# A change to a kernel

A Trainium2 kernel in Tile. Each change is traced through the code before it is run; then its result is given, and at the end why.

## The inputs

From the reference program:

~~~python
D_MODEL = 1024
BATCH = 1
SEQ = 256
DEPTH = 1
GRID_W = 64
CTX_LEN = 256
W_CONV = 1024
CONV_K = 31
W_LRU = 1024
LRU_HEADS = 8
LRU_HEAD_DIM = W_LRU // LRU_HEADS
LRU_CONV_K = 4
LRU_C = 8.0
N_GROUPS = 4
EXPERTS_PER_GROUP = 4
N_EXPERTS = N_GROUPS * EXPERTS_PER_GROUP
TOP_K_IN_GROUP = 2
D_EXPERT = 512
EPS = 1e-6
SPLITS = (W_CONV, 2 * W_CONV, 2 * W_CONV + W_LRU, 2 * W_CONV + 2 * W_LRU, 2 * W_CONV + 2 * W_LRU + D_MODEL)
REC0 = 2 * W_CONV + W_LRU
REC1 = 2 * W_CONV + 2 * W_LRU
IN_COLS = 2 * W_CONV + 2 * W_LRU + 2 * D_MODEL
kernel_name = "hybrid_conformer_rglru_hmoe_prefix_block"
~~~

The reference program's inputs, by name, type and shape:

~~~text
x: float32 [1, 256, 1024]
c: float32 [1, 1024]
ctx: float32 [1, 256, 1024]
c_ctx: float32 [1024]
w_ada: float32 [1, 1024, 6144]
b_ada: float32 [1, 6144]
g_mix: float32 [1, 1024]
w_in: float32 [1, 1024, 6144]
b_in: float32 [1, 6144]
conv_w: float32 [1, 31, 1024]
conv_b: float32 [1, 1024]
ln_g: float32 [1, 1024]
ln_b: float32 [1, 1024]
w_pa: float32 [1, 1024, 1024]
lru_conv_w: float32 [1, 4, 1024]
lru_conv_b: float32 [1, 1024]
w_r_f: float32 [1, 8, 128, 128]
b_r_f: float32 [1, 8, 128]
w_i_f: float32 [1, 8, 128, 128]
b_i_f: float32 [1, 8, 128]
lam_f: float32 [1, 1024]
w_r_b: float32 [1, 8, 128, 128]
b_r_b: float32 [1, 8, 128]
w_i_b: float32 [1, 8, 128, 128]
b_i_b: float32 [1, 8, 128]
lam_b: float32 [1, 1024]
w_pb: float32 [1, 1024, 1024]
w_o: float32 [1, 1024, 1024]
g_ffn: float32 [1, 1024]
w_grp: float32 [1, 1024, 4]
b_grp: float32 [1, 4]
w_er: float32 [1, 1024, 16]
b_er: float32 [1, 16]
w_gate: float32 [1, 16, 1024, 512]
w_up: float32 [1, 16, 1024, 512]
w_down: float32 [1, 16, 512, 1024]
g_final: float32 [1024]
~~~

## The kernel

This version passes the check below. Parts that the changes do not touch are left out, as marked.

~~~python
from contextlib import ExitStack
import concourse.bass as bass
import concourse.tile as tile
from concourse import mybir
from concourse._compat import with_exitstack
F32 = mybir.dt.float32
F32R = mybir.dt.float32r
BF = mybir.dt.bfloat16
I32 = mybir.dt.int32
AF = mybir.ActivationFunctionType
ALU = mybir.AluOpType
AX = mybir.AxisListType
PSUM = bass.MemoryType.PSUM
D = 1024
N = 256
NEXP = 16
FE = 512
EPS = 1e-6
XR0 = 3072
CAP = 64
STATIC = (8, 9, 10, 11)
NB = 15
NT = 8
# ... lines 24 to 38 stand in the diff
@with_exitstack
def hybrid_block(ctx: ExitStack, tc: tile.TileContext, a, out):
    nc = tc.nc
    in_order = [True]
    def io(ins):
        if in_order[0]:
            tc.keep_in_program_order(ins)
        return ins
    V, P, S, T = nc.vector, nc.gpsimd, nc.scalar, nc.tensor
    dma, dma2, dma3 = nc.sync.dma_start, nc.scalar.dma_start, nc.gpsimd.dma_start
    def keep_order(engines, since=0):
        for e in engines:
            before = None
            for ins in nc.cur_bb.bb.instructions[since:]:
                if ins.engine == e.engine:
                    if before is not None:
                        tc.add_manual_dep(ins, before, mybir.DependencyInfo(mybir.DependencyClass.NoSync,
                                                                            mybir.DependencyReason.DATA),
                                          reason="program order")
                    before = ins.name
    def pool(stack, name, side="left", **kw):
        return stack.enter_context(tc.tile_pool(name=name, bufs=1, side=side, **kw))
    cp = pool(ctx, "const")
    bp = pool(ctx, "big")
    wp = pool(ctx, "weights")
    front = ctx.enter_context(ExitStack())
    fp = pool(front, "front")
    ps = ctx.enter_context(tc.tile_pool(name="ps", bufs=1, space=PSUM))
    def big(shape, dt, name):
        return bp.tile(list(shape), dt, name=name, tag="b8", bufs=NB)
    def half(shape, dt=F32, name="t1"):
        return cp.tile(list(shape), dt, name=name, tag="t1", bufs=NS)
    def tmp(shape, dt=F32, name="t2"):
        return cp.tile(list(shape), dt, name=name, tag="t2", bufs=NT)
    def bank(tag, bufs, shape=(128, 512), dt=F32):
        return ps.tile(list(shape), dt, name=tag, tag=tag, bufs=bufs)
    def accum(i):
        return bank(("acca", "accb")[i % 2], 2)
    def misc(shape=(128, 512), dt=F32):
        return bank("misc", 2, shape, dt)
    def side_bank(shape=(128, 512)):
        return bank("side", 2, shape)
    def raw_tile(shape):
        return wp.tile(list(shape), F32, name="raw", tag="raw", bufs=NR)
    def bcast_rows(ap, n):
        return bass.AP(tensor=ap.tensor, offset=ap.offset, ap=[[0, 128], [1, n]])
# ... lines 85 to 89 left out
    io(dma(cc[:, :, 0], a["c"][0].rearrange("(p k) -> p k", k=8)))
    io(dma2(cc[:, :, 1], a["c_ctx"].rearrange("(p k) -> p k", k=8)))
    xin = big([128, 2, D], F32, "xin")
    xv = a["x"][0].rearrange("(b p) d -> p b d", p=128)
    io(dma(xin, xv))
    wada = a["w_ada"][0].rearrange("(p k) c -> p k c", k=8)
    jp = tmp([128, 128], I32, name="jp")
    io(P.iota(jp, pattern=[[1, 128]], base=0, channel_multiplier=-1))
    slots0 = cp.tile([128, 129], F32, name="slots0")
    io(P.iota(slots0, pattern=[[1, 129]], base=0, channel_multiplier=0,
# ... lines 100 to 102 left out
    io(V.tensor_scalar(ident, jp, 0.0, None, op0=ALU.is_equal))
    utri = cp.tile([128, 128], BF, name="utri")
    io(V.tensor_scalar(utri, jp, 0.0, None, op0=ALU.is_gt))
# ... lines 106 to 111 left out
    io(V.memset(inv, 1.0 / D))
# ... lines 113 to 121 left out
    io(S.activation(th, cc, AF.Tanh, scale=0.5))
    sc = fp.tile([128, 8, 32], F32, name="sc")
    io(V.memset(sc, 0.0))
    io(V.scalar_tensor_tensor(th, th, 1.0, cc, op0=ALU.add, op1=ALU.mult))
    io(V.tensor_scalar(sc[:, :, 0:2], th, 0.5, None, op0=ALU.mult))
    adas = tc.dram_tile([2, 4, 512], F32, name="adas")
    ada_w, ada_sum = {}, {}
    def ada_load(n):
        g, k = n // 8 + 1, n % 8
        ada_w[n] = raw_tile([128, 2048])
        dma(ada_w[n], wada[:, k, 2048 * g:2048 * g + 2048])
    def ada_step(n):
        g, k = n // 8, n % 8
        if k == 0:
            ada_sum[g] = misc()
        for j in range(4):
            T.matmul(ada_sum[g][32 * j:32 * j + 32, :], sc[:, k], ada_w[n][:, 512 * j:512 * j + 512],
                     start=(k == 0), stop=(k == 7))
    def ada_store(g):
        arow = tmp([128, 512], name="arow")
        S.activation(arow, ada_sum[g], AF.Copy)
        dma(adas[g], arow.rearrange("(j r) c -> j r c", r=32)[:, 0, :])
    win = a["w_in"][0]
    win_k = win.rearrange("(k p) c -> p k c", p=128)
    wsc, wraw = {}, {}
    rows = big([128, 2, D], F32, "rows")
    VI, NV, small_loads = {}, 0, []
    brows = tmp([12, 512], name="brows")
    rows3 = rows[0:3, 1]
# ... lines 151 to 157 stand in the diff
                     ("brf", a["b_r_f"].rearrange("l h d -> l (h d)")),
                     ("bif", a["b_i_f"].rearrange("l h d -> l (h d)")),
                     ("brb", a["b_r_b"].rearrange("l h d -> l (h d)")),
                     ("bib", a["b_i_b"].rearrange("l h d -> l (h d)"))):
        n = ap.shape[0]
        VI[name] = NV
        small_loads.append((rows[NV:NV + n, 0], ap))
        NV += n
    def some_small(n):
        for dst, src in small_loads[:n]:
            io(dma(dst, src))
        del small_loads[:n]
    def wload(src):
        raw = raw_tile((128, 4, 512))
        io(dma(raw, src))
        return raw
    for s4, c0 in enumerate((1024, 0, 1024, 0)):
        for i in range(2):
            wsc[s4, i] = big([128, 8, 256], F32, "wsc")
            io(dma(wsc[s4, i], wada[:, :, 1024 * i + 256 * s4:1024 * i + 256 * s4 + 256]))
            some_small(2 + 2 * (s4 > 0))
        wraw[c0, s4 // 2] = wload(win_k[:, 4 * (s4 // 2):4 * (s4 // 2) + 4, c0:c0 + 512])
        some_small(2)
    def wload(src):
        raw = raw_tile((128, 4, 512))
        io(dma(raw, src))
        return raw
    MAGIC = 0x5F3759DF
    def rsqrt(m, shape, alloc, e=V):
        y = alloc(shape, "rsy")
        t = alloc(shape, "rst")
        h = alloc(shape, "rsh")
        io(e.tensor_scalar(y.bitcast(I32), m.bitcast(I32), 1, None, op0=ALU.logical_shift_right))
        io(e.tensor_scalar(y.bitcast(I32), y.bitcast(I32), -1, MAGIC, op0=ALU.mult, op1=ALU.add))
        io(e.tensor_scalar(h, m, -0.5, None, op0=ALU.mult))
        n = shape[1]
        for _ in range(3):
            if n == 2:
                for b in range(n):
                    bs = slice(b, b + 1)
                    io(e.scalar_tensor_tensor(t[:, bs], y[:, bs], h[:, bs], y[:, bs], op0=ALU.mult, op1=ALU.mult))
                for b in range(n):
                    bs = slice(b, b + 1)
# ... lines 201 to 208 left out
        io(V.tensor_scalar(m, ssq, EPS, None, op0=ALU.add))
        return rsqrt(m, [128, 2], lambda s, n: cp.tile(s, F32, name=name + n))
    xnT = [big([128, 4, 512], F32, f"xnT{i}") for i in range(2)]
    def norm_scaled(si, src):
        xn = big([128, 2, D], F32, "xn")
        ssq = cp.tile([128, 2], F32, name=f"ssq{si}")
        for b in range(2):
            io(S.activation(xn[:, b], src[:, b], AF.Square, scale=1.0 / 32.0, accum_out=ssq[:, b:b + 1]))
        rs = row_rstd(ssq, f"rm{si}")
        for b in range(2):
            io(S.activation(xn[:, b], src[:, b], AF.Copy, scale=rs[:, b:b + 1]))
        return xn
    def norm_turned(si, xn):
        for b in range(2):
            for h in range(2):
                pt = bank("side" if si == 0 and b else "misc", 2, (128, 4, 128))
                for q in range(4):
                    t = 4 * h + q
                    io(T.transpose(pt[:, q, :], xn[:, b, 128 * t:128 * t + 128], ident))
                c0 = 256 * si + 128 * b
                io(V.tensor_copy(xnT[h][:, :, c0:c0 + 128], pt))
    xn_x = norm_scaled(1, xin)
    hxh, hxl = [], []
    for i in range(2):
        hxh.append(big([128, 4, 512], F32R, f"hxh{i}"))
        hxl.append(big([128, 4, 512], F32R, f"hxl{i}"))
    v3 = fp.tile([128, 8, 3], F32, name="v3")
    mod = fp.tile([128, 2, 2, 8], F32, name="mod")
    gsc = fp.tile([128, 2, 8], F32, name="gsc")
    def modulate(rr, c0, ts):
        hxs = {}
        for t in ts:
            hxs[t] = tmp([128, 256], name="hxt")
            io(V.tensor_scalar(hxs[t], xnT[t // 4][:, t % 4, c0:c0 + 256], gsc[:, rr, t:t + 1], mod[:, 0, rr, t:t + 1],
                               op0=ALU.mult, op1=ALU.add))
# ... lines 244 to 250 stand in the diff
            for k in range(8):
                r = 64 * (k % 2) + 32 * i
                io(T.matmul(pm[r:r + 32, :], sc[:, k], wsc[s4, i][:, k], start=(k < 2), stop=(k > 5)))
        arow = tmp([128, 256], name="arow")
        io(S.copy(arow, pm))
        return arow
    def modulation(s4, arow):
        pa = side_bank((128, 2, 2, 2))
        ts = slice(2 * s4, 2 * s4 + 2)
        for q in range(2):
            io(T.matmul(pa[:, q].rearrange("p i r -> p (i r)"), arow[:, 128 * q:128 * q + 128], rsel,
                        start=True, stop=True))
        io(V.tensor_tensor(mod[:, :, :, ts], pa.rearrange("p q i r -> p i r q"),
                        v3[:, ts, 1:3].rearrange("p q i -> p i q")[:, :, None].to_broadcast([128, 2, 2, 2]), op=ALU.add))
# ... lines 265 to 279 stand in the diff
    def mms(ops, start, stop, w=1):
        first, final = {}, {}
        n = [(i, pr) for i in range(len(ops)) for pr in ((0, 0), (0, 1) if w == 0 else (1, 0))] + \
            [(i, (1, 0) if w == 0 else (0, 1)) for i in range(len(ops))]
        for j, (i, pr) in enumerate(n):
            first.setdefault(id(ops[i][0]), j)
            final[id(ops[i][0])] = j
        for j, (i, pr) in enumerate(n):
            o, l, r = ops[i]
            ins = io(T.matmul(o, l[pr[0]], r[pr[1]], start=start and first[id(o)] == j,
                              stop=stop and final[id(o)] == j))
        return ins
    last = [None]
    def add_bias(o, i, stop=False):
        io(T.matmul(o, bsel[:, i:i + 1].to_broadcast([44, 128]), bhl, start=True, stop=stop))
    def project(act, w, c0, split=False):
        wv = w.rearrange("(k p) c -> p k c", p=128)
        o = [accum(0), accum(1)]
        for h in range(2):
            w = wsplit(wload(wv[:, 4 * h:4 * h + 4, c0:c0 + 512]))
            for bs in ((0,), (1,)) if split and h else ((0, 1),):
                for q in range(2):
                    last[0] = mms([(o[b], [x(4 * h + k, b) for x in act], w[k])
                                   for k in (2 * q, 2 * q + 1) for b in bs],
                                  start=(h + q == 0), stop=(h + q == 2))
        return o
    hx = [lambda kk, b, x=x: x[kk // 4][:, kk % 4, 256 + 128 * b:384 + 128 * b] for x in (hxh, hxl)]
    def cm(t):
        return lambda kk, b: t[:, kk, 128 * b:128 * b + 128]
    def to_cm(src, alt=False):
        pt = bank("side" if alt else "misc", 2, (128, 4, 128))
# ... lines 311 to 317 stand in the diff
        for b in range(2):
            io(S.activation(ts[b], og[c0][b], AF.Tanh, scale=0.5))
        return ts
    def glu_mul(ts, c0):
        for b in range(2):
# ... lines 323 to 341 stand in the diff
    def glu_product(c0, s4):
        mms([(og[c0][b], [x(2 * s4 + k, b) for x in hx], wglu[c0, s4][k]) for k in range(2) for b in range(2)],
            start=False, stop=(s4 == 3))
    wglu = {}
    cols = (1536, XR0, 512, XR0 + 512, 2048, 2560, 5120, 5632, 4096, 4608)
    wraws, wparts, outs = {}, {}, og
    def fetch(n):
        if n < 2 * len(cols):
            h, c0 = n % 2, cols[n // 2]
            wraws[n] = wload(win_k[:, 4 * h:4 * h + 4, c0:c0 + 512])
    def cast(n, q):
        if n < 2 * len(cols):
            wparts[n, q] = wsplit_half(wraws[n], q)
    def product(n, q):
        h, c0 = n % 2, cols[n // 2]
        turned_ = XR0 <= c0 < XR0 + D
        if h + q == 0:
            outs[c0] = [accum(t) for t in range(4 if turned_ else 2)]
            if not turned_:
                for b in range(2):
                    add_bias(outs[c0][b], c0 // 512)
        o, w = outs[c0], wparts[n, q]
        if turned_:
            last[0] = mms([(o[t], [x[:, 128 * t:128 * t + 128] for x in w[k]],
                            (hxh[h][:, 2 * q + k], hxl[h][:, 2 * q + k])) for k in range(2) for t in range(4)],
# ... lines 367 to 371 left out
    for _ in range(WARM0):
        T.matmul(warm[:, 0:128], ident, ident, start=True, stop=True)
    pms = modulation_sums(0)
    pv = side_bank((128, 8, 3))
    for t in range(8):
        io(T.transpose(pv[:, t], rows3[:, 128 * t:128 * t + 128], ident[0:3, 0:3]))
    io(V.tensor_copy(v3, pv))
    io(V.tensor_copy(bhl[0:12, :], brows))
    io(V.tensor_tensor(bhl[32:44, :], brows, bhl[0:12, :].bitcast(F32), op=ALU.subtract))
# ... lines 381 to 401 left out
    ct = big([128, 2, D], F32, "ct")
    dma(ct, a["ctx"][0].rearrange("(b p) d -> p b d", p=128))
    fetch(1)
    modulation(3, pms)
    pv = side_bank((128, 8, 64))
    for t in range(8):
        T.transpose(pv[:, t, 0:NV], rows[0:NV, 0, 128 * t:128 * t + 128], ident[0:NV, 0:NV])
    vt = fp.tile([128, 8, NV], F32, name="vt")
    S.activation(vt, pv[:, :, 0:NV], AF.Copy)
    def vec(name, t, off=0):
        i = VI[name] + off
        return vt[:, t, i:i + 1]
# ... lines 414 to 416 left out
    def constants():
# ... lines 418 to 420 left out
        yield
        V.scalar_tensor_tensor(ab, mx, 2.0, lam, op0=ALU.mult, op1=ALU.add)
        yield
        V.tensor_scalar(ab, ab, 87.0, None, op0=ALU.min)
        yield
        V.memset(sx, 1.0)
        yield
        V.memset(ng, 0.0)
        yield
        for j in range(6, -1, -1):
            st_ = float(2 ** j)
            V.tensor_scalar(gt, ab, st_ * LN2_HI, None, op0=ALU.is_ge)
            yield
            V.scalar_tensor_tensor(ab, gt, -st_ * LN2_HI, ab, op0=ALU.mult, op1=ALU.add)
            yield
            V.scalar_tensor_tensor(ng, gt, st_, ng, op0=ALU.mult, op1=ALU.add)
            yield
            V.tensor_scalar(gt, gt, 2.0 ** -st_ - 1.0, 1.0, op0=ALU.mult, op1=ALU.add)
            yield
            V.tensor_tensor(sx, sx, gt, op=ALU.mult)
            yield
        V.scalar_tensor_tensor(ab, ng, LN2_HI - LN2, ab, op0=ALU.mult, op1=ALU.add)
        yield
        V.tensor_scalar(ee, ab, -1.0 / 10, 1.0, op0=ALU.mult, op1=ALU.add)
        yield
        for j in range(9, 0, -1):
            V.tensor_tensor(ee, ee, ab, op=ALU.mult)
            yield
            V.tensor_scalar(ee, ee, -1.0 / j, 1.0, op0=ALU.mult, op1=ALU.add)
            yield
        V.tensor_tensor(ee, ee, sx, op=ALU.mult)
        yield
        V.tensor_scalar(zz, ee, 2.0, None, op0=ALU.add)
        yield
        V.reciprocal(zz, zz)
        yield
        V.tensor_tensor(zz, zz, ee, op=ALU.mult)
        yield
        V.tensor_tensor(z2, zz, zz, op=ALU.mult)
        yield
        V.tensor_scalar(pol, z2, 1.0 / 17.0, 1.0 / 15.0, op0=ALU.mult, op1=ALU.add)
        yield
        for cf in (13, 11, 9, 7, 5, 3, 1):
            V.tensor_tensor(pol, pol, z2, op=ALU.mult)
            yield
            V.tensor_scalar(pol, pol, 1.0 / cf, None, op0=ALU.add)
            yield
        V.tensor_tensor(pol, pol, zz, op=ALU.mult)
        yield
        V.scalar_tensor_tensor(pol, pol, 2.0, mx, op0=ALU.mult, op1=ALU.add)
        yield
        V.tensor_scalar(n8, pol, -8.0, None, op0=ALU.mult)
        yield
        V.tensor_scalar(p4, pol, 4.0, None, op0=ALU.mult)
        yield
        V.tensor_scalar(lnh, vt[:, :, VI["ln_g"]:VI["ln_g"] + 2], 0.5, None, op0=ALU.mult)
        yield
    consts = constants()
# ... lines 479 to 491 left out
    PAT = "b" * (sum(L0) + sum(L1)) + "r" * NR + "wwww" + "b" * L2
    groups = [("s", 0, 2), ("s", 2, 2)] + [("d", r, 4 if r == 8 else 2) for r in RANKS]
    chunks = []
    for g, (_, _, ne) in enumerate(groups):
        for key, kk in ((0, 8), (1, 8), (2, 4)):
            for h in range(2):
                for i in range(ne):
                    chunks.append((g, key, i, h, kk))
# ... lines 500 to 502 left out
    def chunk_tile(m):
        nxt[1] += 1
        kind = PAT[(nxt[1] - 1) % len(PAT)]
        if kind == "b":
            return big([128, m, 2048 // m], F32, "ew")
        tag, bufs = {"r": ("raw", NR), "w": ("ws", 4)}[kind]
        return wp.tile([128, m, 2048 // m], F32, name="ew", tag=tag, bufs=bufs)
    def load_chunk(p, key, i, h, kk, idx=None):
        m = kk // 2
        t = wt[p, key, i, h] = chunk_tile(m)
        if idx is None:
            src = wex[key][STATIC[groups[p][1] + i]].rearrange("(p k) c -> p k c", k=kk)
            return dma(t, src[:, m * h:m * h + m, :])
        return P.indirect_dma_start(out=t.rearrange("p k c -> p (k c)"), out_offset=None,
                                    in_=wex[key].rearrange("e (r k) c -> (e r) (k c)", k=m),
                                    in_offset=bass.IndirectOffsetOnAxis(ap=idx[:, i, h:h + 1], axis=0))
    def next_items():
# ... lines 520 to 522 left out
        for i in range(2):
# ... lines 524 to 532 left out
            for src, dst in ((posl, pd), (w16, wd)):
                V.tensor_tensor(q, src, sb, op=ALU.mult)
# ... lines 535 to 540 left out
    def load(n, event=None):
        for c in chunks[nxt[0]:nxt[0] + n]:
            kind, r, ne = groups[c[0]]
            ins = load_chunk(*c, idx=None if kind == "s" else idxd[:, r:r + ne])
# ... lines 545 to 547 left out
    yc = big([128, 8, 256], F32, "yc")
    yl = big([128, 8, 256], F32, "yl")
    gT = big([128, 8, 256], F32, "gT")
    wrec = [[a["w_r_f"][0], a["w_i_f"][0]], [a["w_r_b"][0], a["w_i_b"][0]]]
    gws, xrs, xcs, las, lts = {}, {}, {}, {}, {}
    def gate_weights(g):
        gws[g] = big([128, 2, 2, 4, 128], F32, "gw")
        for d in range(2):
            for m in range(2):
                dma(gws[g][:, d, m], wrec[d][m][4 * g:4 * g + 4].rearrange("h i j -> i h j"))
    def branch_in(g):
        o = outs[XR0 + 512 * g]
        xrs[g] = [tmp([128, 2, 256], name="xr") for _ in range(4)]
        for t in range(4):
            S.activation(xrs[g][t].rearrange("p s n -> p (s n)"), o[t], AF.Identity, bias=vec("bxr", 4 * g + t))
    def branch_conv(g):
        xc = xcs[g] = big([128, 4, 2, 256], F32, "xc")
        for t in range(4):
            ct_ = 4 * g + t
            xr = xrs[g][t]
            S.activation(xc[:, t], xr, AF.Identity, scale=vec("lcw", ct_, 2), bias=vec("lcb", ct_))
            for j, (o0, o1) in ((0, (2, 256)), (1, (1, 256)), (3, (0, 255))):
                xo = xc[:, t, :, o0:o1]
                V.scalar_tensor_tensor(xo, xr[:, :, o0 + j - 2:o1 + j - 2], vec("lcw", ct_, j), xo,
                                       op0=ALU.mult, op1=ALU.add)
    def gate_product(g, d, m, t, dst):
        o1 = side_bank()
        T.matmul(o1, gws[g][:, d, m, t], xcs[g][:, t].rearrange("p s n -> p (s n)"), start=True, stop=True)
        i = VI["brf"] + 2 * d + m
        S.activation(dst, o1, AF.Sigmoid, bias=vt[:, 4 * g + t, i:i + 1])
    def decay(g, d, ts):
        if 0 in ts:
            las[g, d] = big([128, 4, 512], F32, "la")
            lts[g, d] = big([128, 4, 512], F32, "lt")
        la, lt = las[g, d], lts[g, d]
        for t in ts:
            gate_product(g, d, 0, t, la[:, t])
            S.activation(lt[:, t], la[:, t], AF.Tanh, scale=p4[:, 4 * g + t, d:d + 1])
    def exps(g, d):
        for t in range(4):
            la = las[g, d][:, t]
            S.activation(la, la, AF.Exp, scale=n8[:, 4 * g + t, d:d + 1])
    def roots(g, d):
# ... lines 591 to 603 stand in the diff
            ct_ = 4 * g + t
            if d == 0:
                hh = tmp([128, 256])
                V.tensor_tensor_scan(hh, la[:, t, 0:256], lt[:, t, 0:256], 0.0, op0=ALU.mult, op1=ALU.add)
                V.tensor_tensor_scan(yl[:, ct_], la[:, t, 256:512], lt[:, t, 256:512], hh[:, 255:256],
                                     op0=ALU.mult, op1=ALU.add)
            else:
                hh = tmp([128, 512])
                V.tensor_tensor_scan(hh[:, 0:256][:, ::-1], la[:, t, 0:256][:, ::-1],
# ... lines 613 to 619 stand in the diff
        if part == 0:
            gel[h] = [tmp([128, 512]) for _ in range(2)]
        for b in range(2):
            q2 = gel[h][b]
            if part == 0:
                S.activation(q2, oy[b], AF.Square)
                P.tensor_scalar(q2, q2, 0.044715, 1.0, op0=ALU.mult, op1=ALU.add)
            if part == 1:
                V.tensor_tensor(q2, q2, oy[b], op=ALU.mult)
            if part == 2:
                S.activation(q2, q2, AF.Tanh, scale=0.7978845608028654)
            if part == 3:
                V.scalar_tensor_tensor(q2, q2, 1.0, oy[b], op0=ALU.add, op1=ALU.mult)
            if part == 4:
                S.activation(gT[:, 4 * h:4 * h + 4, 128 * b:128 * b + 128], to_cm(q2, b == 1), AF.Copy, scale=0.5)
    def gate_end(i, h):
        if i not in tg:
            tg[i] = big([128, 2, D], F32, f"tga{i}")
# ... lines 638 to 660 stand in the diff
            gates[1] = glu_tanh(1536)
        elif part == 1:
            glu_mul(gates[1], 512)
        else:
            glu(1, gates[1])
    parts = ((0, 1), (2, 3))
    actions = {
# ... lines 668 to 674 stand in the diff
    def do(n, i):
        for f, args in todo.get(4 * n + i, ()):
            f(*args)
    traced = len(nc.cur_bb.bb.instructions)
    for n in range(2 * len(cols)):
        fetch(n + 2)
        if n == 1:
# ... lines 682 to 707 stand in the diff
            wr = cp.tile([128, 8, 20], F32, name="wr")
            br20 = cp.tile([128, 20], F32, name="br20")
            for t, ap in ((wr[:, :, 0:4], a["w_grp"][0].rearrange("(k p) c -> p k c", p=128)),
                          (wr[:, :, 4:20], a["w_er"][0].rearrange("(k p) c -> p k c", p=128)),
                          (br20[:, 0:4], bcast_rows(a["b_grp"][0], 4)), (br20[:, 4:20], bcast_rows(a["b_er"][0], 16))):
                after(dma(t, ap), last[0])
        if 2 <= n < 18:
            if n < 17:
                ada_load(n - 1)
            ada_step(n - 2)
        if n in (10, 18):
            ada_store(n // 10 - 1 if n == 10 else 1)
    in_order[0] = False
# ... lines 721 to 728 stand in the diff
        P.tensor_tensor(prods[-1], gT[:, t:t + 2], yl[:, t:t + 2], op=ALU.mult)
    mh = big([128, 8, 256], F32R, "mh")
    ml = big([128, 8, 256], F32R, "ml")
    for t in range(0, 8, 2):
        S.activation(mh[:, t:t + 2], prods[t // 2], AF.Copy)
        P.tensor_tensor(ml[:, t:t + 2], prods[t // 2], mh[:, t:t + 2].bitcast(F32), op=ALU.subtract)
    xt = big([128, 2, D], F32, "xt")
    after(dma(xt, xv), last[0])
    ev_hx = last[0]
    load(sum(L0), ev_hx)
    load(L1[0], ev_hx)
    pmn = misc((128, 256))
    for t in range(8):
        T.matmul(pmn, inv, yc[:, t], start=(t == 0), stop=(t == 7))
    pvr = misc((128, 256))
    for t in range(8):
        V.tensor_tensor(yc[:, t], yc[:, t], pmn, op=ALU.subtract)
        q2 = tmp([128, 256])
        S.activation(q2, yc[:, t], AF.Square)
        T.matmul(pvr, inv, q2, start=(t == 0), stop=(t == 7))
    lm = tmp([128, 256], name="lm")
    V.tensor_scalar(lm, pvr, EPS, None, op0=ALU.add)
    ly = rsqrt(lm, [128, 256], lambda s, n: tmp(s, name=n))
    ah = big([128, 8, 256], F32R, "ah")
    al = big([128, 8, 256], F32R, "al")
    for t in range(8):
        V.tensor_tensor(yc[:, t], yc[:, t], ly, op=ALU.mult)
        w2 = tmp([128, 256])
        S.activation(w2, yc[:, t], AF.Identity, scale=lnh[:, t, 0:1], bias=lnh[:, t, 1:2])
        t2 = tmp([128, 256])
        S.activation(t2, w2, AF.Tanh)
# ... lines 760 to 766 stand in the diff
        ob = project((cm(mh), cm(ml)), a["w_pb"][0], 512 * h)
        load(L1[1 + h], last[0])
        for b in range(2):
            V.scalar_tensor_tensor(mg[:, b, hs], tg[1][:, b, hs], 1.0, ob[b], op0=ALU.add, op1=ALU.mult)
    ev_pb = last[0]
    adv = adas.rearrange("g j c -> (g j c)")
    rw1 = big([128, 2, D], F32, "rw1")
    gt1, sc2 = rw1[:, 0], rw1[:, 1]
    gt2 = cp.tile([128, D], F32, name="gt2")
    rows6, brow6, gain6 = (tmp([6, 512], name=n) for n in ("rows6", "brow6", "gain6"))
    V.memset(gain6, 1.0)
    after(dma(gain6[4:6], a["g_ffn"][0].rearrange("(h c) -> h c", c=512)), ev_pb)
    bada = a["b_ada"][0, 2048:6144]
    for i, r in enumerate((0, 3, 2)):
        for dst, src in ((brow6, bada), (rows6, adv)):
            after(dma(dst[2 * i:2 * i + 2], src[1024 * r:1024 * r + 1024].rearrange("(h c) -> h c", c=512)), ev_pb)
    one6 = cp.tile([6, 1], F32, name="one6")
    V.tensor_tensor(one6, ident[0:6, 4:5], ident[0:6, 5:6], op=ALU.add)
    V.tensor_tensor(rows6, rows6, brow6, op=ALU.add)
    V.scalar_tensor_tensor(rows6, rows6, one6, gain6, op0=ALU.add, op1=ALU.mult)
    S.activation(bhl[0:6, :], rows6, AF.Copy)
    V.tensor_tensor(bhl[32:38, :], rows6, bhl[0:6, :].bitcast(F32), op=ALU.subtract)
    for i, dst in enumerate((gt1, gt2, sc2)):
        for h in range(2):
            po = side_bank()
# ... lines 792 to 794 left out
    after(dma(gf8, a["g_final"].rearrange("(k c) -> k c", c=128)), ev_pb)
    sh8 = cp.tile([128, 8], F32, name="sh8")
    shb = cp.tile([128, 8], F32, name="shb")
    for dst, src in ((shb, bada), (sh8, adv)):
        after(dma(dst, src[1024:2048].rearrange("(p k) -> p k", k=8)), ev_pb)
    V.tensor_tensor(sh8, sh8, shb, op=ALU.add)
    shk = tmp([8, 128], name="shk")
    shkb = tmp([8, 128], name="shkb")
    for dst, src in ((shkb, bada), (shk, adv)):
        after(dma(dst, src[1024:2048].rearrange("(k p) -> k p", p=128)), ev_pb)
    V.tensor_tensor(shk, shk, shkb, op=ALU.add)
    psh = side_bank((128, 8))
    T.transpose(psh, shk, ident[0:8, 0:8])
    shT = cp.tile([128, 8], F32, name="shT")
    V.tensor_copy(shT, psh)
    psr = side_bank((128, 20))
    for k in range(8):
        T.matmul(psr, shT[:, k:k + 1].to_broadcast([128, 128]), wr[:, k], start=(k == 0), stop=(k == 7))
    V.tensor_tensor(br20, br20, psr, op=ALU.add)
    gh = big([128, 8, 256], F32R, "gh")
    gl = big([128, 8, 256], F32R, "gl")
    for h in range(2):
        hs = slice(512 * h, 512 * h + 512)
        oa = project((cm(ah), cm(al)), a["w_pa"][0], 512 * h)
        load(L1[3 + h], last[0])
        for b in range(2):
# ... lines 821 to 824 left out
            S.activation(t3, to_cm(mg[:, b, hs]), AF.Copy, scale=0.5)
            sl = (slice(None), slice(4 * h, 4 * h + 4), slice(128 * b, 128 * b + 128))
            S.activation(gh[sl], t3, AF.Copy)
            V.tensor_tensor(gl[sl], t3, gh[sl].bitcast(F32), op=ALU.subtract)
    ssq2 = cp.tile([128, 2, 2], F32, name="ssq2")
    xsh = big([128, 2, 8, 128], F32R, "xsh")
    xsl = big([128, 2, 8, 128], F32R, "xsl")
    lg20 = cp.tile([128, 2, 20], F32, name="lg20")
    def stay_warm(n):
        t = accum(1)
        for _ in range(n):
            tc.keep_in_program_order(T.matmul(t[:, 0:128], ident, ident, start=True, stop=True))
    plg = [None, None]
    for h in range(2):
        hs = slice(512 * h, 512 * h + 512)
        oo = project((cm(gh), cm(gl)), a["w_o"][0], 512 * h, split=True)
        for b in range(2):
# ... lines 842 to 848 left out
            S.activation(t2, xt[:, b, hs], AF.Square, scale=1.0 / 32.0, accum_out=ssq2[:, b, h:h + 1])
            if h == 0:
                plg[b] = side_bank((128, 20))
            else:
                stay_warm(WARM[b])
            for k in range(4 * h, 4 * h + 4):
                tc.keep_in_program_order(T.matmul(plg[b], xsT[:, k % 4], wr[:, k], start=(k == 0), stop=(k == 7)))
            xk = xs.rearrange("t (p k) -> t k p", k=8)
            ps_ = slice(64 * h, 64 * h + 64)
            S.activation(xsh[:, b, :, ps_], xk, AF.Copy)
            P.tensor_tensor(xsl[:, b, :, ps_], xk, xsh[:, b, :, ps_].bitcast(F32), op=ALU.subtract)
    front.close()
    ep = pool(ctx, "experts")
    eps.append(ep)
# ... lines 863 to 871 left out
    def small(shape, name, dt=F32):
        return rp.tile([128] + shape, dt, name=name)
    def onehot(dst, at, n):
        m = at.shape[2]
# ... lines 876 to 881 left out
    def gather(dst, sg, ns, kb, first=False):
        pr = side_bank((128, ns))
        for b in range(2):
            ins = T.matmul(pr, r2s[b].to_broadcast([128, 128]), sg[:, b].bitcast(F32), start=(b == 0), stop=(b == 1))
# ... lines 886 to 889 left out
        for k0 in range(0, 8, kb):
            pt = bank("accb", 2, (128, kb, ns)) if first and k0 // kb % 2 else misc((128, kb, ns))
            for k in range(k0, k0 + kb):
                i = 0
                for b in range(2):
                    for src in (xsh, xsl):
                        ins = T.matmul(pt[:, k - k0], src[:, b, k, :], sg[:, b], start=(i == 0), stop=(i == 3))
# ... lines 897 to 900 left out
            for k in range(k0, k0 + kb):
                S.activation(dst[:, k], dst[:, k], AF.Identity, bias=sh8[:, k:k + 1])
    def gathered(*parts, first=False):
        sg = tmp([128, 2, 256], F32R, name="sg")
        c = 0
        for at, n in parts:
            onehot(sg[:, :, c:c + n * at.shape[2]], at, n)
            c += n * at.shape[2]
        hg = big([128, 8, 256], F32, "hg")
        gather(hg, sg, 256, 2, first)
        return sg, hg
# ... lines 912 to 918 left out
    pin(V.tensor_tensor(rk, rk, eq, op=ALU.add))
    place = small([10, 4], "place")
    pin(V.tensor_reduce(place, rk, op=ALU.add, axis=AX.X))
# ... lines 922 to 930 left out
    pc = side_bank((128, 3, 16))
    stay_warm(WARM[2])
    tc.keep_in_program_order(T.matmul(pc[:, 0], utri, mk16[:, 0], start=True, stop=True))
    tc.keep_in_program_order(T.matmul(pc[:, 1], onesb, mk16[:, 0], start=True, stop=False))
    tc.keep_in_program_order(T.matmul(pc[:, 1], utri, mk16[:, 1], start=False, stop=True))
    tc.keep_in_program_order(T.matmul(pc[:, 2], onesb, mk16[:, 0], start=True, stop=False))
    tc.keep_in_program_order(T.matmul(pc[:, 2], onesb, mk16[:, 1], start=False, stop=True))
# ... lines 938 to 943 left out
    V.tensor_reduce(gmx, gl4, op=ALU.max, axis=AX.X)
    gd = small([2, 4], "gd")
    V.tensor_tensor(gd, gl4, gmx[:, :, None].to_broadcast([128, 2, 4]), op=ALU.subtract)
    S.activation(gd, gd, AF.Tanh, scale=-0.5)
    V.tensor_scalar(gd, gd, 1.0, None, op0=ALU.add)
    V.reciprocal(gd, gd)
    pg = small([2], "pg")
    V.tensor_reduce(pg, gd, op=ALU.add, axis=AX.X)
    V.tensor_scalar(pg, pg, 2.0, -4.0, op0=ALU.mult, op1=ALU.add)
    V.reciprocal(pg, pg)
    V.tensor_scalar(pg, pg, 0.25, None, op0=ALU.mult)
# ... lines 955 to 959 left out
    V.tensor_reduce(dd, es, op=ALU.add, axis=AX.X)
    S.activation(dd, dd, AF.Tanh, scale=-0.5)
    V.tensor_tensor(sgn, sgn, dd[:, :, :, None].to_broadcast(e44), op=ALU.mult)
    V.tensor_tensor(sgn, two[:, :, 1:5], sgn, op=ALU.subtract)
# ... lines 964 to 968 left out
    P.iota(iota16, pattern=[[1, 16]], base=-16, channel_multiplier=0, allow_small_or_imprecise_dtypes=True)
    row0 = ep.tile([128, 2], F32, name="row0")
    P.iota(row0, pattern=[[1, 2]], base=4096, channel_multiplier=2, allow_small_or_imprecise_dtypes=True)
# ... lines 972 to 981 left out
    V.tensor_reduce(rank, gr, op=ALU.add, axis=AX.X)
# ... lines 983 to 994 left out
    for src, dsts in ((pos, ((posd[:, :, 0:2], 0), (posd[:, :, 4:14], 2))), (w16, ((wd12, 0),))):
        V.tensor_tensor(sq, selb, src[:, :, None].to_broadcast([128, 2, 12, 16]), op=ALU.mult)
        for dst, r in dsts:
            V.tensor_reduce(dst, sq[:, :, r:r + dst.shape[2]], op=ALU.add, axis=AX.X)
    V.tensor_scalar(posd[:, :, 2:4], posd[:, :, 0:2], -float(CAP), None, op0=ALU.add)
    done = small([16], "done")
    V.tensor_scalar(done, rank, 2.0, float(CAP), op0=ALU.is_lt, op1=ALU.mult)
    V.tensor_scalar(done, done, float(CAP), None, op0=ALU.add)
    few = small([16], "few")
    for r, d in ((8.0, -float(CAP // 2)), (12.0, float(CAP // 2))):
        V.tensor_scalar(few, rank, r, d, op0=ALU.is_ge, op1=ALU.mult)
        V.tensor_tensor(done, done, few, op=ALU.add)
    rem = ep.tile([128, 16], F32, name="rem")
    V.tensor_tensor(rem, pc[:, 2], done, op=ALU.subtract)
    posl = ep.tile([128, 2, 16], F32, name="posl")
    V.tensor_tensor(posl, pos, done[:, None].to_broadcast([128, 2, 16]), op=ALU.subtract)
# ... lines 1011 to 1019 left out
    gfin = pool(ctx, "late").tile([128, D], F32, name="gfin")
    def count(i):
        return nc.values_load(cint[0:1, i:i + 1], min_val=0, max_val=N)
    def to_slots(st, sg):
        pst = misc((128, 2, 128))
        for b in range(2):
            T.transpose(pst[:, b, :], sg[:, b].bitcast(F32), ident)
        V.tensor_copy(st, pst)
    def swiglu(t1, ac, g, u, n):
        S.activation(t1[:n], g, AF.Tanh, scale=0.5)
# ... lines 1030 to 1032 left out
    def scatter(od, st, ws, sums):
        yvs = [tmp([128, 512], name="yv") for _ in range(2)] if sums else [None, None]
        for c in range(2):
# ... lines 1036 to 1039 left out
            if not sums:
                yh, yl = (tmp([128, 512], F32R, name=n) for n in ("yh", "yl"))
                S.activation(yh, yv, AF.Copy)
                V.tensor_tensor(yl, yv, yh.bitcast(F32), op=ALU.subtract)
                add(c, [(st, yh), (st, yl)])
# ... lines 1045 to 1049 left out
    def add(c, ops):
        cs = slice(512 * c, 512 * c + 512)
        for b in range(2):
            po = side_bank()
            for i, (s_, y) in enumerate(ops):
                T.matmul(po, s_[:, b, :], y, start=(i == 0), stop=(i == len(ops) - 1))
            V.tensor_tensor(xt[:, b, cs], xt[:, b, cs], po, op=ALU.add)
    ssq3 = cp.tile([128, 2, 2], F32, name="ssq3")
    def square(b, h):
        t2 = tmp([128, 512])
        S.activation(t2, xt[:, b, 512 * h:512 * h + 512], AF.Square, scale=1.0 / 32.0, accum_out=ssq3[:, b, h:h + 1])
    def up(p, ne, key, sls):
        o = [accum(j) for j in range(len(sls))]
        n = 128 // ne
        for k in range(8):
            for j, sl in enumerate(sls):
                for i in range(ne):
                    T.matmul(o[j][n * i:n * i + n, :], sl(i, k), wt[p, key, i, k // 4][:, k % 4, :],
# ... lines 1068 to 1071 left out
    def down(p, ne, at, final=True):
        od = [accum(1), accum(1)]
        n = 128 // ne
        for h in range(2):
            for c in range(2):
                for k in (2 * h, 2 * h + 1):
                    for i in range(ne):
                        T.matmul(od[c][n * i:n * i + n, :], at[:, k, n * i:n * i + n],
# ... lines 1080 to 1083 left out
    def turned(ac, n):
        pt = misc((128, 4, 128))
        for q in range(4):
            T.transpose(pt[:, q, :n], ac[:n, q, :], ident[:n, :n])
        return pt[:, :, :n]
    def slot_weights(sg, w):
        ne = w.shape[2]
        n = 128 // ne
        ws = eps[0].tile([128, 1], F32, name="ws", tag="ws", bufs=3)
        pw = side_bank((128, ne))
        for b in range(2):
            T.matmul(pw, sg[:, b].bitcast(F32), w[:, b], start=(b == 0), stop=(b == 1))
# ... lines 1096 to 1098 left out
    def run(p, ne, sls):
        acs = []
        for og, ou in zip(up(p, ne, 0, sls), up(p, ne, 1, sls)):
            t1, ac = tmp([128, 512], name="t1"), tmp([128, 4, 128], name="ac")
            swiglu(t1, ac, og, ou, 128)
            acs.append(ac)
        return acs
    def finish(p, ne, ac, sg, ws, final=True, sums=False):
# ... lines 1107 to 1109 left out
        to_slots(st, sg)
# ... lines 1111 to 1113 left out
    def extra_pair():
        pd, wd, idx = next_items()
        sg, hg = gathered((pd, C2))
        s2 = tmp([128, 2, 2, CAP], F32R, name="s2")
        V.tensor_copy(s2, sg.rearrange("t b (i s) -> t b i s", i=2)[:, :, :, 0:CAP].bitcast(F32))
# ... lines 1119 to 1124 left out
    def group(p, parts):
        kind, r, ne = groups[p]
        w = (wst if kind == "s" else wd12)[:, :, r:r + ne]
        acs = run(p, ne, [columns(hg, c, 128 // ne, 128 // ne) for _, hg, c in parts])
        def rest():
            for j, (sg, _, c) in enumerate(parts):
                sl = sg[:, :, c:c + 128]
                finish(p, ne, acs[j], sl, slot_weights(sl, w), j == len(parts) - 1,
                       p + 1 == len(groups) and j == len(parts) - 1)
# ... lines 1134 to 1141 left out
    def parts_of(p):
        kind, r, _ = groups[p]
        key, c = slot_of[kind, r]
        if key not in made:
            made[key] = gathered(*places[key])
        return [(*made[key], x) for x in ((0, C2) if (kind, r) == ("d", 0) else (c,))]
    def gains():
        for h in range(2):
            pg_ = side_bank()
            for k in range(4):
                T.matmul(pg_[:, 128 * k:128 * k + 128], ident[0:8, 4 * h + k:4 * h + k + 1].to_broadcast([8, 128]), gf8,
                         start=True, stop=True)
            S.activation(gfin[:, 512 * h:512 * h + 512], pg_, AF.Copy)
    parts = parts_of(0)
    for p in range(len(groups)):
        then = group(p, parts)
        if p + 1 == len(groups):
            gains()
            then()
        else:
            parts = parts_of(p + 1)
            then()
    with tc.If(count(0) > 0):
        extra_pair()
        with tc.If(count(0) > 2):
            extra_pair()
            with tc.If(count(0) > 4):
                extra_pair()
                with tc.If(count(0) > 6):
                    extra_pair()
    ms3 = cp.tile([128, 2], F32, name="ms3")
    V.scalar_tensor_tensor(ms3, ssq3[:, :, 0], EPS, ssq3[:, :, 1], op0=ALU.add, op1=ALU.add)
    ov_ = out[0].rearrange("(b p) d -> p b d", p=128)
    xg = [tmp([128, 512], name="xg") for _ in range(4)]
    for h in range(2):
        hs = slice(512 * h, 512 * h + 512)
        P.tensor_tensor(xg[h], xt[:, 0, hs], gfin[:, hs], op=ALU.mult)
    r3 = rsqrt(ms3, [128, 2], lambda s, n: cp.tile(s, F32, name="r3" + n))
    for h in range(2):
        hs = slice(512 * h, 512 * h + 512)
        V.scalar_tensor_tensor(xg[2 + h], xt[:, 1, hs], r3[:, 1:2], gfin[:, hs], op0=ALU.mult, op1=ALU.mult)
# ... lines 1183 to 1189 stand in the diff
def kernel(**inputs):
    import numpy as _np
    import concourse.bacc as _bacc
    from concourse.bass_utils import run_bass_kernel_spmd as _run
    nc = _bacc.Bacc("TRN2", target_bir_lowering=False, num_devices=1)
    arrays, aps = {}, {}
    for name in _INS:
# ... lines 1197 to 1202 stand in the diff
    r = _run(nc, [arrays], core_ids=[0])
    return r.results[0]["out_0_dram"]
~~~

## The check

Each version is built for the chip and then run in the instruction-level simulator with its race detector on. The run must end, and the outputs must be finite and agree with the reference within bounds. A version can fail by a data race, a semaphore race, a deadlock, NaN or inf, wrong values, a read of memory that it has not written, or a refusal by the build. The simulator fills memory that was never written with NaN and refuses most reads of bytes that still belong to an earlier tile. Tile gives a tile its slot at its first write; tiles of one tag take their slots in the order in which the code first writes them, while other ready work may be reordered; a deadlock over slots is found when the kernel is built.

## Change 1, to the kernel above

~~~diff
--- before.py
+++ after.py
@@ -24,15 +24,13 @@
 NS = 2
 WARM = (4, 4, 8, 3)
 NR = 3
+ROW = 96
 L0 = (1, 1)
 L1 = (2, 1, 1, 0, 4)
 L2 = 1
 WARM0 = 36
-PLAN = "4:Z 7:V 17:X0 18:C0 22:R000 23:R010 24:U 24:R001 25:G 29:E00 29:R011 29:E01 30:Q00 31:Q01 31:X1 32:I011 34:I000 36:C1 36:I001 37:S000 39:I010 39:N00 40:S001 42:R100 43:R101 43:R110 44:S011 44:R111 45:N01 45:S010 46:N02 46:E11 48:N03 49:N04 50:N10 50:N11 50:E10 52:N12 52:Q10 53:N13 56:I100 57:Q11 58:I101 60:T10 61:N14 61:S101 62:S100 64:I111 65:T11 68:I110 70:S111 71:S110 78:T00"
+PLAN = "4:Z 4:W0 5:F0 6:F1 7:V 9:W1 9:K0 9:F2 12:K1 12:F3 15:K2 17:X0 18:C0 18:K3 21:W2 22:R000 23:R010 24:U 24:R001 25:G 25:F4 25:F5 26:W3 28:K4 28:F6 29:E00 29:R011 29:E01 30:Q00 30:K5 30:F7 31:Q01 31:X1 32:I011 32:K6 34:I000 35:K7 36:C1 36:I001 37:S000 39:I010 39:N00 40:S001 42:R100 43:R101 43:R110 44:S011 44:R111 45:N01 45:S010 46:N02 46:E11 48:N03 49:N04 50:N10 50:N11 50:E10 52:N12 52:Q10 53:N13 56:I100 57:Q11 58:I101 60:T10 61:N14 61:S101 62:S100 64:I111 65:T11 68:I110 70:S111 71:S110 78:T00"
 GW1 = 9
-FILL = (0, 15, 27, 0, 8, 0, 44, 32, 1, 0, 17, 7, 17, 6, 23, 0, 16, 5, 28, 9)
-SHARE = ((0, 0), (0, 0), (0, 0), (0, 0), (1, 1), (0, 0), (0, 0), (1, 2), (1, 0), (2, 0), (0, 0), (0, 0), (2, 2), (0, 0), (2, 1), (1, 1), (1, 1), (1, 0), (2, 0), (0, 2), (2, 2))
-DRIVE = (('10', '00'), ('00', '00'), ('00', '00'), ('00', '00'))
 RANKS = (2, 4, 0, 8, 6)
 LN2 = 0.6931471805599453
 LN2_HI = 355.0 / 512.0
@@ -151,7 +149,7 @@
     small_loads.append((rows3[0:1], a["g_mix"]))
     small_loads.append((rows3[1:3], a["b_ada"][0, 0:2048].rearrange("(r c) -> r c", c=D)))
     small_loads.append((brows, a["b_in"][0].rearrange("(r c) -> r c", c=512)))
-    for name, ap in (("conv_w", a["conv_w"][0]), ("conv_b", a["conv_b"]), ("ln_g", a["ln_g"]),
+    for name, ap in (("conv_b", a["conv_b"]), ("ln_g", a["ln_g"]),
                      ("ln_b", a["ln_b"]), ("lcw", a["lru_conv_w"][0]), ("lcb", a["lru_conv_b"]),
                      ("bxr", a["b_in"][:, XR0:XR0 + D]),
                      ("lam_f", a["lam_f"]), ("lam_b", a["lam_b"]),
@@ -244,7 +242,7 @@
             io(S.activation(hxh[t // 4][:, t % 4, c0:c0 + 256], hxs[t], AF.Copy))
         for t in ts:
             hi, lo = (x[t // 4][:, t % 4, c0:c0 + 256] for x in (hxh, hxl))
-            io((P if rr and t % 2 else V).tensor_tensor(lo, hxs[t], hi.bitcast(F32), op=ALU.subtract))
+            io(V.tensor_tensor(lo, hxs[t], hi.bitcast(F32), op=ALU.subtract))
     def modulation_sums(s4):
         pm = misc((128, 256))
         for i in range(2):
@@ -265,15 +263,11 @@
         io(V.scalar_tensor_tensor(gsc[:, :, ts], mod[:, 1, :, ts], 1.0,
                                v3[:, None, ts, 0].to_broadcast([128, 2, 2]), op0=ALU.add, op1=ALU.mult))
         modulate(0, 256, (2 * s4, 2 * s4 + 1))
-    lo_share = [(1, 1)]
     def wsplit_half(raw, q):
         w = wp.tile([128, 2, 2, 512], F32R, name="ws", tag="ws", bufs=4)
         src = raw[:, 2 * q:2 * q + 2]
         S.activation(w[:, 0], src, AF.Copy)
-        n = lo_share[0][q]
-        for e, ks in ((V, slice(0, n)), (P, slice(n, 2))):
-            if ks.stop > ks.start:
-                io(e.tensor_tensor(w[:, 1, ks], src[:, ks], w[:, 0, ks].bitcast(F32), op=ALU.subtract))
+        io(V.tensor_tensor(w[:, 1], src, w[:, 0].bitcast(F32), op=ALU.subtract))
         return [(w[:, 0, k], w[:, 1, k]) for k in range(2)]
     def wsplit(raw):
         return wsplit_half(raw, 0) + wsplit_half(raw, 1)
@@ -311,7 +305,26 @@
         for q in range(4):
             T.transpose(pt[:, q, :], src[:, 128 * q:128 * q + 128], ident)
         return pt
-    zpad = []
+    zd = tc.dram_tile([2, 128, 4, 4 * ROW + 8], F32, name="zd")
+    z4s, csw, cps = {}, {}, {}
+    def conv_fetch(t):
+        z4s[t] = big([128, 4, 4 * ROW], F32, "z4")
+        src = zd[t // 4, :, t % 4, 0:4 * ROW].rearrange("(i c) x -> c i x", i=4)
+        for r in range(4):
+            dma3(z4s[t][32 * r:32 * r + 32], bass.AP(tensor=src.tensor, offset=src.offset + r, ap=src.ap))
+    def conv_weights(u):
+        csw[u] = big([128, 2, 4, 8, 32], F32, "csw")
+        dma(csw[u], a["conv_s"][:, 2 * u:2 * u + 2])
+    def conv(t):
+        if t % 2 == 0:
+            cps[t // 2] = side_bank((128, 2, 256))
+        o = cps[t // 2][:, t % 2]
+        z = z4s[t].rearrange("p i (r w) -> p i r w", r=4)
+        for m in range(8):
+            for i in range(4):
+                T.matmul(o[32 * i:32 * i + 32], csw[t // 2][:, t % 2, i, m], z[:, i, :, 4 * m:4 * m + 64],
+                         start=(m == 0), stop=(m == 7))
+        S.activation(yc[:, t], o, AF.Identity, bias=vec("conv_b", t))
     og = {}
     def glu_tanh(c0):
         ts = [tmp([128, 512]) for _ in range(2)]
@@ -323,19 +336,15 @@
             io(V.scalar_tensor_tensor(ts[b], ts[b], 1.0, og[c0][b], op0=ALU.add, op1=ALU.mult))
     zs = []
     def pads(h):
-        zs.append(big([128, 4, 4, 94], F32, f"zpad{h}"))
+        zs.append(big([128, 4, 4, ROW], F32, f"zpad{h}"))
         P.memset(zs[h][:, :, :, 0:15], 0.0)
-        P.memset(zs[h][:, :, :, 79:94], 0.0)
+        P.memset(zs[h][:, :, :, 79:ROW], 0.0)
     def glu(h, ts):
         z = zs[h]
         for b in range(2):
             S.activation(z[:, :, 2 * b:2 * b + 2, 15:79],
                          to_cm(ts[b], b == 1).rearrange("p q (r w) -> p q r w", r=2), AF.Copy, scale=0.5)
-        zpad.append(z)
-        for q in range(4):
-            t = 4 * h + q
-            S.activation(yc[:, t].rearrange("p (r w) -> p r w", r=4), z[:, q, :, 0:64], AF.Identity,
-                         scale=vec("conv_w", t, 0), bias=vec("conv_b", t))
+        dma3(zd[h, :, :, 0:4 * ROW], z.rearrange("p q r w -> p q (r w)"))
     def glu_split(c0, h):
         for q in range(2):
             wglu[c0, 2 * h + q] = wsplit_half(wraw[c0, h], q)
@@ -591,13 +600,12 @@
         S.activation(lts[g, d], lts[g, d], AF.Sqrt)
     def drive(g, d, ts):
         la, lt, xc = las[g, d], lts[g, d], xcs[g]
-        e1, e2 = ((P, V)[int(x)] for x in DRIVE[2 * g + d][ts[0] // 2])
         for t in ts:
             sg = tmp([128, 512])
             gate_product(g, d, 1, t, sg)
-            e1.tensor_tensor(sg, sg, xc[:, t].rearrange("p s n -> p (s n)"), op=ALU.mult)
+            V.tensor_tensor(sg, sg, xc[:, t].rearrange("p s n -> p (s n)"), op=ALU.mult)
             V.scalar_tensor_tensor(lt[:, t], la[:, t], 1.0, lt[:, t], op0=ALU.add, op1=ALU.mult)
-            e2.tensor_tensor(lt[:, t], lt[:, t], sg, op=ALU.mult)
+            V.tensor_tensor(lt[:, t], lt[:, t], sg, op=ALU.mult)
     def scan(g, d, ts):
         la, lt = las[g, d], lts[g, d]
         for t in ts:
@@ -613,7 +621,7 @@
                                      lt[:, t, 0:256][:, ::-1], 0.0, op0=ALU.mult, op1=ALU.add)
                 V.tensor_tensor_scan(hh[:, 256:512][:, ::-1], la[:, t, 256:512][:, ::-1],
                                      lt[:, t, 256:512][:, ::-1], hh[:, 0:1], op0=ALU.mult, op1=ALU.add)
-                P.tensor_tensor(yl[:, ct_], yl[:, ct_], hh[:, 256:512], op=ALU.add)
+                V.tensor_tensor(yl[:, ct_], yl[:, ct_], hh[:, 256:512], op=ALU.add)
     gel, tg = {}, {}
     def gelu(h, part):
         oy = outs[2048 + 512 * h]
@@ -638,23 +646,6 @@
         og = outs[4096 + 1024 * i + 512 * h]
         for b in range(2):
             S.activation(tg[i][:, b, 512 * h:512 * h + 512], og[b], AF.Tanh, scale=0.5)
-    def taps():
-        for h in range(2):
-            for j in range(1, 31):
-                for t in range(4 * h, 4 * h + 4):
-                    while h >= len(zpad):
-                        yield False
-                    yo = yc[:, t].rearrange("p (r w) -> p r w", r=4)
-                    V.scalar_tensor_tensor(yo, zpad[h][:, t % 4, :, j:j + 64], vec("conv_w", t, j), yo,
-                                           op0=ALU.mult, op1=ALU.add)
-                    yield True
-    conv = taps()
-    def fill(n, i):
-        k = (FILL[n] + 3 - i) // 4
-        while k > 0 and next(conv, False):
-            k -= 1
-            for _ in range(3):
-                next(consts, None)
     gates = {}
     def glu1(part):
         if part == 0:
@@ -668,7 +659,8 @@
         "V": lambda: glu1(0), "U": lambda: glu1(1), "G": lambda: glu1(2), "Z": lambda: glu(0, gs),
         "X": branch_in, "C": branch_conv, "E": exps, "Q": roots, "N": gelu, "T": gate_end,
         "R": lambda g, d, i: decay(g, d, parts[i]), "I": lambda g, d, i: drive(g, d, parts[i]),
-        "S": lambda g, d, i: scan(g, d, parts[i])}
+        "S": lambda g, d, i: scan(g, d, parts[i]),
+        "F": conv_fetch, "W": conv_weights, "K": conv}
     todo = {}
     for where, what in (w.split(":") for w in PLAN.split()):
         todo.setdefault(int(where), []).append((actions[what[0]], [int(x) for x in what[1:]]))
@@ -682,26 +674,21 @@
             ada_load(0)
         if n == 2:
             gate_weights(0)
-        if n == 4:
-            for _ in consts:
-                pass
+        if n < 4:
+            for _ in range(23):
+                next(consts, None)
         if n == 5:
             pads(1)
         if n == GW1:
             gate_weights(1)
-        lo_share[0] = SHARE[n]
         do(n, 0)
-        fill(n, 0)
         cast(n + 1, 0)
         do(n, 1)
-        fill(n, 1)
         product(n, 0)
         cast(n + 1, 1)
         do(n, 2)
-        fill(n, 2)
         product(n, 1)
         do(n, 3)
-        fill(n, 3)
         if n == 0:
             pads(0)
             context_rows()
@@ -721,8 +708,6 @@
     keep_order((T, S, nc.sync))
     keep_order((V, P), traced)
     gate_end(0, 1)
-    for _ in conv:
-        pass
     prods = []
     for t in range(0, 8, 2):
         prods.append(tmp([128, 2, 256]))
@@ -760,7 +745,6 @@
         V.scalar_tensor_tensor(t2, t2, 1.0, w2, op0=ALU.add, op1=ALU.mult)
         S.activation(ah[:, t], t2, AF.Copy)
         P.tensor_tensor(al[:, t], t2, ah[:, t].bitcast(F32), op=ALU.subtract)
-    lo_share[0] = (2, 0)
     mg = tg[1]
     for h in range(2):
         hs = slice(512 * h, 512 * h + 512)
@@ -1183,7 +1167,7 @@
         dma(ov_[:, 1, hs], xg[2 + h])
         S.activation(xg[h], xg[h], AF.Copy, scale=r3[:, 0:1])
         dma2(ov_[:, 0, hs], xg[h])
-_INS = ["x", "c", "ctx", "c_ctx", "w_ada", "b_ada", "g_mix", "w_in", "b_in", "conv_w", "conv_b", "ln_g", "ln_b",
+_INS = ["x", "c", "ctx", "c_ctx", "w_ada", "b_ada", "g_mix", "w_in", "b_in", "conv_b", "ln_g", "ln_b",
         "w_pa", "lru_conv_w", "lru_conv_b", "w_r_f", "b_r_f", "w_i_f", "b_i_f", "lam_f", "w_r_b", "b_r_b",
         "w_i_b", "b_i_b", "lam_b", "w_pb", "w_o", "g_ffn", "w_grp", "b_grp", "w_er", "b_er", "w_gate", "w_up",
         "w_down", "g_final"]
@@ -1197,6 +1181,15 @@
         v = _np.ascontiguousarray(inputs[name])
         arrays[f"in_{name}_dram"] = v
         aps[name] = nc.dram_tensor(f"in_{name}_dram", v.shape, mybir.dt.from_np(v.dtype), kind="ExternalInput").ap()
+    cw = _np.zeros((4, 32, 8, 4, 8, 32), _np.float32)
+    taps = _np.zeros((32, D), _np.float32)
+    taps[:31] = inputs["conv_w"][0]
+    taps = taps.reshape(8, 4, 8, 4, 32)
+    for c in range(32):
+        cw[:, c, :, :, :, c] = taps[..., c].transpose(1, 2, 3, 0)
+    cw = cw.reshape(128, 8, 4, 8, 32)
+    arrays["in_conv_s_dram"] = cw
+    aps["conv_s"] = nc.dram_tensor("in_conv_s_dram", cw.shape, F32, kind="ExternalInput").ap()
     out = nc.dram_tensor("out_0_dram", (1, N, D), F32, kind="ExternalOutput").ap()
     with tile.TileContext(nc, schedule_with_timeline_sim=True) as tc:
         hybrid_block(tc, aps, out)
~~~

### Trace

1. The hunks, in order.
 - Constants: `ROW = 96` is added, `PLAN` gains W/F/K entries, and `FILL`, `SHARE` and `DRIVE` go.
 - `small_loads`: `conv_w` leaves, so the `VI` rows and `NV` shift.
 - `modulate`, `wsplit_half`, `drive` and `scan`: shared V/P work becomes V only, and `lo_share` goes.
 - New `zd` DRAM tile [2,128,4,392], and `conv_fetch` (tag b8), `conv_weights` (tag b8), `conv` (tag side, writes `yc`).
 - `pads`/`glu`: rows widen from 94 to 96, `glu` stores to `zd`, and its first tap into `yc` goes.
 - `taps`, `fill` and the drain of `conv` go; `consts` is stepped 23 times for n < 4.
 - Host: `conv_w` leaves `_INS`, and `conv_s` [128,8,4,8,32] is built.

2. Names. Do `lo_share`, `zpad`, `FILL`, `SHARE` or `DRIVE` survive? The printed uses all lie in removed lines. `conv` is now a function, and its old drain `for _ in conv` is gone. `VI["conv_w"]` was read only by `glu` and `taps`. `rows` now holds conv_b 1, ln_g 1, ln_b 1, lcw 4, lcb 1, bxr 1, lam 2 and four gate biases, so `NV` = 15. That fits `pv` of 64 columns. `some_small` drains 6 + 3·10 = 36 entries at most, above the 16 queued.

3. Constants generator. Are 92 steps enough? The printed yields are 1 + 4 + 35 + 2 + 18 + 6 + 14 + 5 = 85, and three lines at the start are left out, which can add about one. The last work, `lnh`, stands before the last yield, so about 86 steps run it. `p4` is first read by `R000` at position 22 (n = 5), after n = 3. Closed.

4. Weights. Tap j = 4m + r: `taps.reshape(8, 4, 8, 4, 32)` indexes (m, r, t, i, c). `taps[..., c].transpose(1, 2, 3, 0)` gives (r, t, i, m), and `cw[:, c, :, :, :, c]` with two integers has shape (4, 8, 4, 8), the same. The flattened partition is 32r + c. `csw[u]` takes [128,2,4,8,32] from `conv_s[:, 2u:2u+2]`, equal shapes and 2048 floats, exactly one b8 slot.

5. Shifted data. `src` is [32, 4, 384] for (c, i, x), with offset + r, landing in partitions 32r..32r+31. So z4[32r+c, i, x] = zd[32i+c, x+r]. The matmul reads `z[:, i, :, 4 * m:4 * m + 64]`: m = 0 reads w 0..63, m = 4 reads 16..79, m = 7 reads 28..91. With r = 3 that is original column 94 at most. Tap 31 is the zero row, and columns 79..95 are zero by `P.memset(zs[h][:, :, :, 79:ROW], 0.0)`. The sum equals the 31-tap convolution that the old code made over `j:j + 64`, with `conv_b` added by the activation. The old tap 0 and bias are both covered.

6. The unwritten pad. `glu` stores `zd[h, :, :, 0:4 * ROW]`, columns 0..383. For r = 3 the fetch reads columns 3..386, so 384..386 are never written. Bounds hold, since a row has 392. The NaN lands in z4 at x = 381..383, which is row 3, w = 93..95; r = 2 gives w = 94, 95 and r = 1 gives w = 95. The matmul stops at w = 91 for every m, so no arithmetic touches it and NaN·0 never arises. Whether the simulator objects to a DMA merely carrying NaN is not settled by the printed lines. This stays open as a risk; by values it closes.

7. PSUM. `cps[u]` is [128,2,256] fp32, 2 KiB, one bank. For each t, four output blocks start at partitions 0, 32, 64 and 96, each with start at m = 0 and stop at m = 7. Do interleaved starts clear each other? The Trainium skill's PSUM page puts the zero region at bank × quadrants written, and each i has its own quadrant. The start for t = 1 clears bits on t = 0's columns, but that group has finished and only data is read. The `S.activation` read of half 0 and the later matmul into half 1 share a bank, and Tile orders same-bank pairs of two engines within a tensor. The output is [32, 256] against rhs [128, 4, 64]: 256 columns each, within 512. The builder's attitude to unequal rank is not printed.

8. Side slots. `cps[2]` is held from K4 (28) to K5 (30), while `29:R011` makes two gate products on tag side with 2 slots. Can the second one wait for `cps[2]`, whose release lies behind it on T? Slots come from a free pool: product one takes the other slot, its Sigmoid frees it, and product two takes it again. K6 (32) to K7 (35) contains I000, the same case. K0–K1 and K2–K3 have no side user between them in `PLAN`. No cycle.

9. Big slots, `NB` = 15. At position 26 the live tiles are hxh/hxl 4, `yc` 1, gw0 1, xc0 1, la/lt for (0,0) and (0,1) 4, which makes 11. Adding csw2, z4[4], z4[5] and csw3 gives 15. zpad1 must be gone before csw3: its last reader is the `dma3` store in G at 25, earlier in order. At 28 K4 comes before F6: z4[4] leaves and z4[6] enters, 15 again. At 30 K5 frees z4[5] and csw2 before F7: 14. At 36 z4[7] and csw3 are gone after K7, so gw1 and xc1 make 13. S000 at 37 adds `yl`, 14. At 43 gw0 and xc0 are gone (I010 at 39), and la/lt(0,0) after S001: 4 + 2 + 2 + 6 = 14. At n = 1: hx 4, zpad0, csw0, z4[0], z4[1], with up to four leftovers, about 12. It fits with nothing to spare at the peak, and each wait is met by earlier program order.

10. Plan order. Z, W0 at 4; F0 at 5, F1 at 6; K0 at 9 and K1 at 12. F2 at 9 and F3 at 12 are after Z. W1 (9) precedes K2 (15). G precedes F4 and F5 at 25 in the list; W2 (21) precedes K4; W3 (26) precedes K6; F6 and F7 precede K6 and K7. All eight `yc` blocks are written by 35, before the mean matmul.

11. DRAM ordering. The DMA page says two DMAs on one queue are not ordered, so the fetch needs the store's semaphore. `zd` is a Tile DRAM tile and the hand-built AP keeps `tensor=src.tensor`, so the access history sees store then fetch. `adas` relies on the same tracking. The fetch's 384-element run with row step 392 stays in its own half.

12. V-only edits. `w[:, 1]`, `src` and `w[:, 0]` are all [128,2,512] and reach both k. Removing P from `drive` and `scan` alters timing only; `keep_order((V, P), traced)` still gives one order consistent with program order.

13. Weighing. The arithmetic, plan order, banks and slot counts close. The riskiest new access is the fetch of columns 384..386, closed for values by `4 * m:4 * m + 64` stopping at w = 91. Next come the exactly full 15 slots. The forecast is a pass, with a read or NaN complaint about the pad as the main alternative.

Verdict before the run: it passes the check (chance of passing: 66 in 100).

### Result

The version produced NaN or inf.

~~~text
NonfiniteError: zd_181 has 128 nan elements, 0.26041666666666663%
~~~

## Trying a fix

Step 6 found it and left it open. The 128 NaNs are column 384 in one r = 1 fetch: 32 × 4 rows, 128 of 49152 elements, 0.2604%. A repair must end the fetch inside columns 0..383; the matmuls need x only through 3·96 + 91 = 379.

~~~diff
--- before.py
+++ after.py
@@ -310,7 +310,8 @@
     def conv_fetch(t):
         z4s[t] = big([128, 4, 4 * ROW], F32, "z4")
-        src = zd[t // 4, :, t % 4, 0:4 * ROW].rearrange("(i c) x -> c i x", i=4)
+        src = zd[t // 4, :, t % 4, 0:4 * ROW - 4].rearrange("(i c) x -> c i x", i=4)
         for r in range(4):
-            dma3(z4s[t][32 * r:32 * r + 32], bass.AP(tensor=src.tensor, offset=src.offset + r, ap=src.ap))
+            dma3(z4s[t][32 * r:32 * r + 32, :, 0:4 * ROW - 4],
+                 bass.AP(tensor=src.tensor, offset=src.offset + r, ap=src.ap))
     def conv_weights(u):
         csw[u] = big([128, 2, 4, 8, 32], F32, "csw")
~~~

The fetch now moves 380 columns, so r = 3 ends at column 382, which the store has written. Columns 380..383 of z4 stay unwritten, but the furthest matmul element is x = 379. Slots and plan order are unchanged, and the build had already accepted both. What remains is a value error or race that the early stop hid; the trace's tap and bank arithmetic argues against one, so a pass is likely. Chance of passing: 86 in 100.

The patched version passed the check.

The run confirms that the narrowed fetch ends the NaN report and that no second fault shows in this check; the patched version was not run on a chip. The patch cures the fault: the stray read is gone, with no added order. It gives up only z4 columns 380 to 383, which no matmul reads. The 8 spare columns of each `zd` row now serve nothing, though they do no harm. The try's "must" is too strong: writing columns 384 to 386 of each `zd` row before the fetch would also have removed the unwritten read.

## Why change 1 failed

The deciding rule comes from the message, together with the stated NaN fill: a DMA's source is tested for NaN, whatever later uses the data. Before the change the taps read the memset and written `zpad` rows in place, at `j:j + 64` inside 94 columns, with no DRAM copy between.

By the code, only the checker objects: a chip would copy stray bytes that no matmul reads. The repair really removes the stray read, but no result depended on it.

The trace in hindsight. Step 6 had the columns, but closed them "by values", asking only whether a matmul used the NaN, and left a DMA "merely carrying NaN" as a risk. Step 13 forecast a pass on that basis. The stated check fails "NaN or inf" and "a read of memory that it has not written", with no exception for a copy. The store's `0:4 * ROW` against a source shifted by `r` was enough to forecast a failure. Of these two kinds of failure, the stated NaN fill of unwritten memory pointed to "NaN or inf".

Step 2 also miscounts. `small_loads` holds three entries plus twelve vectors, which is 15, not 16; the conclusion stands, since up to 36 can be drained. Step 11's 392 is the length of one `zd` row, not the step between the fetch's runs: with `t % 4` fixed, successive channels lie 4 · 392 = 1568 elements apart. The fetch still stays in its own half.

The trace's other risk, the full 15 b8 slots, is unchanged in the patched version, which passed, so it did not fail there.

To carry over. When a change reads a scratch DRAM tile at shifted offsets, compare the last column of each shifted read with the last column stored. In this simulator an unwritten source element fails at the DMA even if no arithmetic uses it.
